# A change to a kernel

A Trainium2 kernel in Tile. Each change is traced through the code before it is run; then its result is given, and at the end why.

## The inputs

From the reference program:

~~~python
D_MODEL = 1024
BATCH = 1
SEQ = 128
DEPTH = 2
DEC_BATCH = 1
DEC_SEQ = 256
PAST_LEN = 128
GRID_W = 64
N_MIXERS = 2
N_ATTN_LAYERS = (DEPTH + 1) // 2
N_GMLP_LAYERS = DEPTH // 2
N_HEADS = 16
HEAD_DIM = D_MODEL // N_HEADS
NA_ROWS = 8
NA_COLS = 16
Q_BLOCK = 128
CHUNK = 128
GMLP_WIDTH = 2 * D_MODEL
GMLP_GROUPS = 16
GMLP_GROUP_DIM = GMLP_WIDTH // GMLP_GROUPS
FFN_DIM = 2816
CONV_W = 3
EPS = 1e-6
kernel_name = 'hybrid_natten_gmlp_diffusion_step'
_drawn_inputs = setup_inputs
def setup_inputs(seed: int = 0) -> dict:
    key = jax.random.key(seed)
    ks = jax.random.split(key, 24)
    D, E, F, G = D_MODEL, GMLP_WIDTH, FFN_DIM, GMLP_GROUPS
    nrm = jax.random.normal
    return {
        'x_prompt': nrm(ks[0], (BATCH, SEQ, D), jnp.float32),
        'x_sample': nrm(ks[1], (DEC_BATCH, DEC_SEQ, D), jnp.float32),
        'cache_k': nrm(ks[2], (DEC_BATCH, N_ATTN_LAYERS, N_HEADS, PAST_LEN, HEAD_DIM), jnp.float32),
        'cache_v': nrm(ks[3], (DEC_BATCH, N_ATTN_LAYERS, N_HEADS, PAST_LEN, HEAD_DIM), jnp.float32),
        'c': nrm(ks[4], (DEC_BATCH, D), jnp.float32),
        'c_ctx': nrm(ks[5], (D,), jnp.float32),
        'w_ada': nrm(ks[6], (DEPTH, D, 6 * D), jnp.float32) * D ** -0.5,
        'b_ada': nrm(ks[7], (DEPTH, 6 * D), jnp.float32) * 0.01,
        'norm_mix_g': 1.0 + 0.02 * nrm(ks[8], (DEPTH, D), jnp.float32),
        'norm_ffn_g': 1.0 + 0.02 * nrm(ks[9], (DEPTH, D), jnp.float32),
        'norm_final_g': 1.0 + 0.02 * nrm(ks[10], (D,), jnp.float32),
        'w_qkv': nrm(ks[11], (N_ATTN_LAYERS, D, 3 * D), jnp.float32) * D ** -0.5,
        'w_attn_out': nrm(ks[12], (N_ATTN_LAYERS, D, D), jnp.float32) * D ** -0.5,
        'rpb': 0.2 * nrm(ks[13], (N_ATTN_LAYERS, N_HEADS, 2 * NA_ROWS - 1, 2 * NA_COLS - 1), jnp.float32),
        'w_gmlp_in': nrm(ks[14], (N_GMLP_LAYERS, D, 2 * E), jnp.float32) * D ** -0.5,
        'g_gmlp_v': 1.0 + 0.02 * nrm(ks[15], (N_GMLP_LAYERS, E), jnp.float32),
        'w_spatial': nrm(ks[16], (N_GMLP_LAYERS, G, CHUNK, CHUNK), jnp.float32) * CHUNK ** -0.5,
        'b_spatial': 1.0 + 0.01 * nrm(ks[17], (N_GMLP_LAYERS, G, CHUNK), jnp.float32),
        'w_gmlp_out': nrm(ks[18], (N_GMLP_LAYERS, E, D), jnp.float32) * E ** -0.5,
        'w_ffn_up': nrm(ks[19], (DEPTH, D, 2 * F), jnp.float32) * D ** -0.5,
        'w_ffn_conv': nrm(ks[20], (DEPTH, CONV_W, 2 * F), jnp.float32) * CONV_W ** -0.5,
        'b_ffn_conv': 0.01 * nrm(ks[21], (DEPTH, 2 * F), jnp.float32),
        'w_ffn_down': nrm(ks[22], (DEPTH, F, D), jnp.float32) * F ** -0.5,
    }
def setup_inputs(seed=0):
    import zlib
    import numpy as np
    out = dict(_drawn_inputs(seed))
    spreads = {}
    factors = {'norm_mix_g': 3.261,
     'norm_ffn_g': 2.982,
     'norm_final_g': 24.02,
     'rpb': 22.872,
     'g_gmlp_v': 186.898,
     'b_spatial': 200.0,
     'b_ffn_conv': 7.213,
     'cache_k': 8.0,
     'cache_v': 8.0}
    for name, (base, spread) in spreads.items():
        noise = np.random.default_rng([zlib.crc32(name.encode()), seed]).standard_normal(out[name].shape)
        drawn = base * np.exp(spread * noise) if base else spread * noise
        out[name] = __import__('jax').numpy.asarray(drawn.astype(out[name].dtype))
    for name, factor in factors.items():
        out[name] = (out[name] * factor).astype(out[name].dtype)
    return out
~~~

## The kernel

This version passes the check below.

~~~python
from contextlib import ExitStack
import concourse.bass as bass
import concourse.tile as tile
from concourse import mybir
from concourse.masks import make_identity
from concourse._compat import with_exitstack
F32 = mybir.dt.float32
F32R = mybir.dt.float32r
BF16 = mybir.dt.bfloat16
AF = mybir.ActivationFunctionType
ALU = mybir.AluOpType
AX = mybir.AxisListType
P = 128
D = 1024
KD = D // P
NPR = 128
NSA = 256
NT = NPR + NSA
GROUPS = ((0, 0, NPR), (1, NPR, NT))
HD = 64
NPAIR = 8
E2 = 2048
NG = 16
FF = 2816
KF = FF // P
EPS = 1e-6
FAR = 1e30
SM, CM, GM, SF, CF, GF = range(6)
O_MIXG, O_FFNG, O_FIN, O_GV, O_CW, O_CB = 0, 16, 32, 40, 56, 320
NPRM = 408
ADA_BUFS = 4
@with_exitstack
def backbone(ctx: ExitStack, tc: tile.TileContext, x_in, cond_in, condr_in, b_ada_in, prm_in,
             ckT_in, cv_in, wsT_in, bs_in, rpb_in, w_ada, w_ada0, w_adaT, w_qk, w_v, w_o, w_gu, w_gv,
             w_gout, w_up, w_down, y_out, skT_out, sv_out):
    nc = tc.nc
    PSUM = bass.MemoryType.PSUM
    cst = ctx.enter_context(tc.tile_pool(name="cst", bufs=1))
    stg = ctx.enter_context(tc.tile_pool(name="stg", bufs=3))
    whp = ctx.enter_context(tc.tile_pool(name="whp", bufs=5))
    wlp = ctx.enter_context(tc.tile_pool(name="wlp", bufs=5))
    adp = ctx.enter_context(tc.tile_pool(name="adp", bufs=ADA_BUFS))
    hp = ctx.enter_context(tc.tile_pool(name="hp", bufs=1))
    tmp = ctx.enter_context(tc.tile_pool(name="tmp", bufs=1))
    ps_mm = ctx.enter_context(tc.tile_pool(name="ps_mm", bufs=3, space=PSUM))
    ps_sc = ctx.enter_context(tc.tile_pool(name="ps_sc", bufs=2, space=PSUM))
    ps_ta = ctx.enter_context(tc.tile_pool(name="ps_ta", bufs=1, space=PSUM))
    ps_tb = ctx.enter_context(tc.tile_pool(name="ps_tb", bufs=1, space=PSUM))
    ps_ad = ctx.enter_context(tc.tile_pool(name="ps_ad", bufs=1, space=PSUM))
    def bank(pool):
        return pool.tile([P, 512], F32, name="bank", tag="bank")
    written = tc.manual_schedule(engines={mybir.EngineType.PE, mybir.EngineType.Activation,
                                          mybir.EngineType.DVE, mybir.EngineType.SP})
    written.__enter__()
    xs = [wlp.tile([P, D], F32R, name="lo", tag="lo").bitcast(F32) for _ in range(3)]
    for b in range(3):
        (nc.sync, nc.scalar)[b % 2].dma_start(xs[b], x_in[b])
    x = [cst.tile([P, NT], F32, name=f"x{k}") for k in range(KD)]
    cond = cst.tile([P, KD, 2], F32, name="cond")
    nc.gpsimd.dma_start(cond, cond_in)
    b_ada = cst.tile([P, 2, 48], F32, name="b_ada")
    nc.gpsimd.dma_start(b_ada, b_ada_in)
    prm = cst.tile([P, NPRM], F32, name="prm")
    nc.gpsimd.dma_start(prm, prm_in)
    zero = cst.tile([P, 1], F32, name="zero")
    nc.vector.memset(zero, 0.0)
    nc.scalar.activation(zero, zero, AF.Silu)
    fill = cst.tile([P, 512], BF16, name="fill")
    nc.vector.memset(fill, 1.0)
    cond_s = cst.tile([P, KD, 32], F32, name="cond_s")
    nc.vector.memset(cond_s, 0.0)
    ident = cst.tile([P, P], F32, name="ident")
    make_identity(nc, ident)
    ones = cst.tile([P, P], F32, name="ones")
    nc.vector.memset(ones, 1.0)
    mhalf = cst.tile([P, 4], F32, name="mhalf")
    nc.vector.memset(mhalf, -0.5)
    def col(o):
        return prm[:, o:o + 1]
    def load(src, ahead=0):
        a, b = src.shape[1], src.shape[2]
        n = a * b
        st = stg.tile([P, 1024], F32, name="st", tag="st")
        hi = whp.tile([P, 1024], F32R, name="hi", tag="hi")
        nc.sync.dma_start(st[:, :n].rearrange("p (a b) -> p a b", b=b), src)
        lo = wlp.tile([P, 1024], F32R, name="lo", tag="lo")
        with tc.high_priority(ahead):
            nc.scalar.copy(hi[:, :n], st[:, :n])
            nc.vector.tensor_tensor(lo[:, :n], st[:, :n], hi[:, :n].bitcast(F32), ALU.subtract)
        return (hi[:, :n].rearrange("p (a b) -> p a b", b=b),
                lo[:, :n].rearrange("p (a b) -> p a b", b=b))
    def mac(out, a, b, start, stop):
        nc.tensor.matmul(out, a[0], b[0], start=start, stop=False)
        nc.tensor.matmul(out, a[0], b[1], start=False, stop=False)
        nc.tensor.matmul(out, a[1], b[0], start=False, stop=stop)
    def split(hi, lo, src):
        nc.scalar.copy(hi, src)
        nc.vector.tensor_tensor(lo, src, hi.bitcast(F32), ALU.subtract)
    mods = [cst.tile([P, 6, KD, 2], F32, name=f"mod{l}") for l in range(2)]
    def gain(l, pc, ks):
        g = (O_MIXG if pc == CM else O_FFNG) + 8 * l
        n = ks.stop - ks.start
        nc.vector.scalar_tensor_tensor(
            mods[l][:, pc, ks], mods[l][:, pc, ks], 1.0,
            prm[:, g + ks.start:g + ks.stop].unsqueeze(2).to_broadcast([P, n, 2]),
            ALU.add, ALU.mult)
    def ada_load(f, late=False):
        w = []
        for hf in range(2):
            st = adp.tile([P, D], F32, name="adw", tag="adw")
            if late:
                nc.vector.memset(st[:, 0:1], 0.0)
            w.append(st.rearrange("p (a b) -> p a b", b=256))
            nc.sync.dma_start(w[hf], w_ada0[f, hf])
        return w
    def ada_products(w):
        pa = bank(ps_ad)
        for kk in range(4):
            for hf in range(2):
                for q in range(2):
                    j = 2 * hf + q
                    nc.tensor.matmul(pa[32 * j:32 * j + 32, 0:P], cond_s[:, 4 * hf + kk, :],
                                     w[hf][:, kk, P * q:P * q + P], start=(kk == 0),
                                     stop=(kk == 3), tile_position=(0, 32 * j))
        sb = tmp.tile([P, 256], F32, name="ada_sb", tag="ada_sb")
        nc.scalar.copy(sb[:, :P], pa[:, :P])
        return sb
    def ada_turned(f, sb, tp):
        nc.tensor.transpose(tp[:, :P], sb[:, :P], ident)
        t = tp[:, :P].rearrange("p (h q r) -> p h q r", h=2, r=32)
        m = mods[0][:, 0:2, f]
        nc.vector.tensor_tensor(m, t[:, 0, :, 0:2],
                                b_ada[:, 0, 0:16].rearrange("p (q k) -> p q k", q=2)[:, :, f]
                                .unsqueeze(2).to_broadcast([P, 2, 2]), ALU.add)
        nc.vector.tensor_tensor(m, m, t[:, 1, :, 0:2], ALU.add)
        gain(0, CM, slice(f, f + 1))
    class Ada:
        def __init__(self):
            order = [(0, GM), (0, SF), (0, CF)]
            self.todo = [(l, pc, k) for l, pc in order for k in range(KD)]
            self.ready = []
            self.pa = self.done = None
        def load(self, n):
            for _ in range(n):
                if len(self.ready) == ADA_BUFS or not self.todo:
                    return
                l, pc, k = self.todo.pop(0)
                t = adp.tile([P, D], F32, name="adw", tag="adw")
                nc.sync.dma_start(t, w_ada[k * P:(k + 1) * P, (pc - GM) * D:(pc - GM + 1) * D])
                self.ready.append((l, pc, k, t))
        def run(self, n):
            for _ in range(n):
                if not self.ready:
                    self.load(1)
                self.one(*self.ready.pop(0))
        def one(self, l, pc, k, t):
            self.flush()
            if k == 0:
                self.pa = bank(ps_ad)
            for j in range(4):
                nc.tensor.matmul(self.pa[32 * j:32 * j + 32, 0:256], cond_s[:, k, :],
                                 t[:, 256 * j:256 * j + 256], start=(k == 0),
                                 stop=(k == KD - 1), tile_position=(0, 32 * j))
            if k == KD - 1:
                sb = tmp.tile([P, 256], F32, name="ada_sb", tag="ada_sb")
                nc.scalar.copy(sb, self.pa[:, 0:256])
                self.done = (l, pc, sb)
        def flush(self):
            if self.done is None:
                return
            l, pc, sb = self.done
            self.done = None
            tp = bank(ps_tb)
            for b in range(2):
                nc.tensor.transpose(tp[:, b * P:(b + 1) * P], sb[:, b * P:(b + 1) * P], ident)
            m = mods[l][:, pc]
            nc.vector.tensor_tensor(
                m.rearrange("p (j b) c -> p j b c", b=2),
                tp[:, 0:256].rearrange("p (b j r) -> p j b r", b=2, r=32)[:, :, :, 0:2],
                b_ada[:, l, pc * 8:pc * 8 + 8].rearrange("p (j b) -> p j b", b=2)
                .unsqueeze(3).to_broadcast([P, 4, 2, 2]), ALU.add)
            if pc == CF:
                gain(l, pc, slice(0, KD))
    ada = Ada()
    class AdaV:
        def __init__(self):
            self.cs = self.junk = None
            def both(l, p, q):
                return [(l, pc, k) for k in range(KD) for pc in (p, q)]
            def one(l, p):
                return [(l, p, k) for k in range(KD)]
            self.todo = (both(1, SM, CM)[:8]
                         + [t for k in range(KD) for t in ((0, GF, k), both(1, SM, CM)[8 + k])]
                         + one(1, GM) + both(1, SF, CF) + one(1, GF))
        def start(self, pool):
            self.cs = [pool.tile([P, D], F32, name=f"cs{c}") for c in range(2)]
            self.junk = pool.tile([P, D], BF16, name="junk")
            for c in range(2):
                nc.sync.dma_start(self.cs[c], condr_in[c:c + 1, :].partition_broadcast(P))
                nc.scalar.activation(self.cs[c], self.cs[c], AF.Silu)
        def run(self, n):
            for _ in range(n):
                l, pc, k = self.todo.pop(0)
                t = adp.tile([P, D], F32, name="adw", tag="adw")
                nc.sync.dma_start(t, w_adaT[l, pc, k])
                m = mods[l][:, pc, k]
                for c in range(2):
                    tc.keep_in_program_order(nc.vector.tensor_tensor_reduce(
                        self.junk, t, self.cs[c], 1.0, 0.0, ALU.mult, ALU.add, m[:, c:c + 1]))
                nc.vector.tensor_scalar(m, m, b_ada[:, l, pc * 8 + k:pc * 8 + k + 1], None, ALU.add)
                if pc in (CM, CF):
                    gain(l, pc, slice(k, k + 1))
    ada_v = AdaV()
    def mod(l, pc, k, c):
        return mods[l][:, pc, k, c:c + 1]
    sq = {}
    def square(k, tag="t384", apart=True):
        sq["last"] = None
        if k == 0:
            sq["acc"] = tmp.tile([P, NT], F32, name="sqacc", tag="sqacc")
            nc.scalar.activation(sq["acc"], x[k], AF.Square)
            return
        t = tmp.tile([P, NT], F32, name="t384", tag=tag, bufs=2 if tag == "t384" else 1)
        nc.scalar.activation(t, x[k], AF.Square)
        if k < KD - 1 or not apart:
            nc.vector.tensor_tensor(sq["acc"], sq["acc"], t, ALU.add)
        else:
            sq["last"] = t
    def sums(pin=False, between=None):
        ss = bank(ps_tb)
        srcs = [src for src in (sq["acc"], sq["last"]) if src is not None]
        for i, src in enumerate(srcs):
            if i and between is not None:
                between()
            for b in range(3):
                mm = nc.tensor.matmul(ss[:, 2 * b:2 * b + 2], src[:, b * P:(b + 1) * P], ones[:, 0:2],
                                 start=(i == 0 and b == 0), stop=(i == len(srcs) - 1 and b == 2))
                if pin:
                    tc.keep_in_program_order(mm)
        return ss
    def inverse(ss):
        v = tmp.tile([P, 4], F32, name="rv", tag="rv", bufs=2)
        return rsqrt(ss[:, 0:6].rearrange("p (b c) -> p b c", c=2)[:, :, 0], v[:, 0:3], 1.0 / D)
    def rms():
        return spread(inverse(sums()))
    def spread(r):
        R = bank(ps_tb)
        for b in range(3):
            mm = nc.tensor.matmul(R[:, b * P:(b + 1) * P], r[:, b:b + 1].to_broadcast([P, P]), ident,
                                  start=True, stop=True)
        return R
    def rsqrt(src, v, scale):
        n = v.shape[1]
        nc.vector.tensor_scalar(v, src, scale, EPS, ALU.mult, ALU.add)
        y = tmp.tile([P, 4], F32, name="ry", tag="ry", bufs=2)[:, :n]
        nc.gpsimd.tensor_tensor(y, v, mhalf[:, :n], ALU.pow)
        t = tmp.tile([P, 4], F32, name="rt", tag="rt", bufs=2)[:, :n]
        nc.vector.tensor_tensor(t, y, y, ALU.mult)
        nc.vector.scalar_tensor_tensor(t, t, -0.5, v, ALU.mult, ALU.mult)
        r = tmp.tile([P, 4], F32, name="rr", tag="rr", bufs=2)[:, :n]
        nc.vector.scalar_tensor_tensor(r, t, 1.5, y, ALU.add, ALU.mult)
        return r
    hhi = hp.tile([P, KD, NT + 2], F32R, name="hhi")
    hlo = hp.tile([P, KD, NT + 2], F32R, name="hlo")
    def modulated(l, shift, scale, k, R):
        u = tmp.tile([P, NT], F32, name="t384", tag="t384", bufs=2)
        for c, a, b in GROUPS:
            nc.vector.scalar_tensor_tensor(u[:, a:b], x[k][:, a:b], mod(l, scale, k, c),
                                           R[:, a:b], ALU.mult, ALU.mult)
            nc.scalar.activation(hhi[:, k, a:b], u[:, a:b], AF.Identity,
                                 bias=mod(l, shift, k, c))
            nc.vector.scalar_tensor_tensor(hlo[:, k, a:b], u[:, a:b], mod(l, shift, k, c),
                                           hhi[:, k, a:b].bitcast(F32),
                                           ALU.add, ALU.subtract)
    def early(nxt, k):
        l, shift, scale = nxt
        split(hhi[:, k, NT:], hlo[:, k, NT:], mods[l][:, shift, k])
        for c, a, b in GROUPS:
            g = mod(l, scale, k, c)
            nc.scalar.activation(hhi[:, k, a:b], x[k][:, a:b], AF.Copy, scale=g)
            nc.vector.scalar_tensor_tensor(hlo[:, k, a:b], x[k][:, a:b], g,
                                           hhi[:, k, a:b].bitcast(F32), ALU.mult, ALU.subtract)
    def norm_first(nxt, units):
        w = [load(u) for u in units]
        Rp = rms()
        R = tmp.tile([P, NT], F32, name="R0", tag="R0")
        nc.scalar.copy(R, Rp[:, :NT])
        ps = [bank(q) for q in (ps_mm, ps_mm, ps_sc, ps_ta)[:len(w)]]
        for k in range(KD):
            for wi, p in zip(w, ps):
                mac(p[:, :NT + 2], wsel(wi, k, slice(0, P)), h(k, slice(0, NT + 2)),
                    k == 0, k == KD - 1)
        for k in range(KD):
            modulated(*nxt, k, R)
        return ps, R
    def late(ps, R, wkp):
        t = wkp.tile([P, NT], F32, name="lt", tag="lt")
        c = wkp.tile([P, 2], F32, name="lc", tag="lc")
        nc.vector.tensor_tensor(t, ps[:, :NT], R, ALU.mult)
        nc.vector.tensor_copy(c, ps[:, NT:NT + 2])
        return t, c
    def h(k, s=slice(0, NT)):
        return hhi[:, k, s], hlo[:, k, s]
    def residual(l, gate, m, ps, nxt=None):
        for c, a, b in GROUPS:
            nc.vector.scalar_tensor_tensor(x[m][:, a:b], ps[:, a:b], mod(l, gate, m, c),
                                           x[m][:, a:b], ALU.mult, ALU.add)
        square(m, apart=nxt is None)
        if nxt is not None:
            early(nxt, m)
        if l == 1 and gate == GF:
            nc.scalar.activation(x[m], x[m], AF.Copy, scale=col(O_FIN + m))
    def wsel(w, k, s):
        return w[0][:, k, s], w[1][:, k, s]
    def attention(pool, wkp):
        mask = pool.tile([P, 64], F32, name="mask")
        nc.gpsimd.memset(mask, 0.0)
        for rr in range(2):
            mk = mask[64 * rr:64 * rr + 64]
            nc.gpsimd.affine_select(out=mk[:, 0:48], in_=mk[:, 0:48], pattern=[[1, 48]],
                                    compare_op=ALU.is_ge, fill=FAR, base=8,
                                    channel_multiplier=-1)
            nc.gpsimd.affine_select(out=mk[:, 16:64], in_=mk[:, 16:64], pattern=[[-1, 48]],
                                    compare_op=ALU.is_ge, fill=FAR, base=7 - 16,
                                    channel_multiplier=1)
        V = pool.tile([P, 3, D], F32, name="V")
        cv = pool.tile([P, D], F32, name="cv")
        ohi = [pool.tile([P, NT], F32R, name=f"ohi{t}") for t in range(NPAIR)]
        olo = [pool.tile([P, NT], F32R, name=f"olo{t}") for t in range(NPAIR)]
        acc = [bank(q) for q in (ps_mm, ps_mm, ps_mm, ps_sc, ps_sc, ps_ta)]
        idle = bank(ps_ad)
        def busy(n, o):
            for _ in range(n):
                nc.tensor.matmul(o, fill[:, 0:P], fill, start=True, stop=True)
        def v_load(k):
            st = stg.tile([P, 1024], F32, name="st", tag="st")
            nc.sync.dma_start(st, w_v[k])
            return st
        def v_high(st):
            hi = whp.tile([P, 1024], F32R, name="hi", tag="hi")
            lo = wlp.tile([P, 1024], F32R, name="lo", tag="lo")
            nc.scalar.copy(hi, st)
            return st, hi, lo
        def v_low(w, a=0, b=1024):
            st, hi, lo = w
            nc.vector.tensor_tensor(lo[:, a:b], st[:, a:b], hi[:, a:b].bitcast(F32), ALU.subtract)
        def shaped(k, R, between=None):
            u = tmp.tile([P, NT], F32, name="t384", tag="t384", bufs=2)
            for c, a, b in GROUPS:
                nc.vector.scalar_tensor_tensor(u[:, a:b], x[k][:, a:b], mod(0, CM, k, c),
                                               R[:, a:b], ALU.mult, ALU.mult)
                nc.scalar.activation(hhi[:, k, a:b], u[:, a:b], AF.Identity, bias=mod(0, SM, k, c))
            if between is not None:
                between()
            for c, a, b in GROUPS:
                nc.vector.scalar_tensor_tensor(hlo[:, k, a:b], u[:, a:b], mod(0, SM, k, c),
                                               hhi[:, k, a:b].bitcast(F32), ALU.add, ALU.subtract)
        def turn_x(k, o, bs):
            for b in bs:
                nc.tensor.transpose(o[:, b * P:b * P + P], xs[b][:, k * P:k * P + P], ident)
        def copy_x(k, o):
            (nc.scalar.copy if k % 2 else nc.vector.tensor_copy)(x[k], o[:, :NT])
        aw = {0: ada_load(0)}
        st = [v_load(0)]
        busy(8, idle)
        ssq = tmp.tile([P, 4], F32, name="ssq", tag="ssq")
        junk = whp.tile([P, D], F32R, name="hi", tag="hi").bitcast(F32)
        for b in range(3):
            if b == 1:
                jv = whp.tile([P, D], F32R, name="hi", tag="hi").bitcast(F32)
                nc.vector.tensor_tensor_reduce(jv, xs[b], xs[b], 1.0, 0.0, ALU.mult, ALU.add, ssq[:, b:b + 1])
            else:
                nc.scalar.activation(junk, xs[b], AF.Square, accum_out=ssq[:, b:b + 1])
            for k in range(6):
                turn_x(k, acc[k], (b,))
            busy(1, idle)
        nc.scalar.activation(cond_s[:, :, 0:2], cond, AF.Silu)
        aw[1] = ada_load(1, True)
        st.append(v_load(1))
        r = rsqrt(ssq[:, 0:3], tmp.tile([P, 4], F32, name="rv", tag="rv", bufs=2)[:, 0:3], 1.0 / D)
        for k in range(6):
            copy_x(k, acc[k])
        busy(4, idle)
        Rp = spread(r)
        sb = ada_products(aw.pop(0))
        aw[2] = ada_load(2)
        st.append(v_load(2))
        for k in (6, 7):
            turn_x(k, acc[k - 2], range(3))
        w = v_high(st.pop(0))
        ada_turned(0, sb, acc[5][:, NT:512])
        shaped(0, Rp, lambda: v_low(w, 0, 512))
        R = tmp.tile([P, NT], F32, name="R0", tag="R0")
        nc.scalar.copy(R, Rp[:, :NT])
        for k in (6, 7):
            copy_x(k, acc[k - 2])
        v_low(w, 512, 1024)
        busy(5, acc[3])
        def v_part(k, w, parts):
            hl = [p.rearrange("p (a b) -> p a b", b=D) for p in w[1:]]
            for half, b in parts:
                mac(acc[3 * half + b], h(k, slice(b * P, (b + 1) * P)),
                    (hl[0][:, 0, 512 * half:512 * half + 512], hl[1][:, 0, 512 * half:512 * half + 512]),
                    k == 0, k == KD - 1)
        def v_out(half):
            for b in range(3):
                (nc.scalar.copy if b != 1 else nc.vector.tensor_copy)(
                    V[:, b, 512 * half:512 * half + 512], acc[3 * half + b])
        parts = [(half, b) for half in range(2) for b in range(3)]
        for k in range(KD - 1):
            if k:
                w2 = v_high(st.pop(0))
                v_low(w2)
            v_part(k, w, parts[:1])
            sb = ada_products(aw.pop(k + 1))
            if k + 3 < KD:
                aw[k + 3] = ada_load(k + 3)
                st.append(v_load(k + 3))
            v_part(k, w, parts[1:2])
            ada_turned(k + 1, sb, bank(ps_tb))
            if not k:
                w2 = v_high(st.pop(0))
            shaped(k + 1, R, None if k else lambda: v_low(w2))
            v_part(k, w, parts[2:])
            w = w2
        allm = slice(0, P)
        HS = (slice(0, HD), slice(HD, P))
        KPARTS = ((V[:, 1], 0), (cv, 256), (V[:, 2], 512))
        def weights():
            for t in range(NPAIR):
                yield w_qk[1, t]
                yield w_qk[0, t]
            yield from (w_o[m] for m in range(KD))
        coming = weights()
        staged, units = [], []
        def fetch():
            src = next(coming, None)
            if src is None:
                return
            st = stg.tile([P, 1024], F32, name="st", tag="st")
            nc.sync.dma_start(st.rearrange("p (a b) -> p a b", b=P), src)
            staged.append(st)
        def ready():
            st = staged.pop(0)
            hi = whp.tile([P, 1024], F32R, name="hi", tag="hi")
            lo = wlp.tile([P, 1024], F32R, name="lo", tag="lo")
            split(hi, lo, st)
            fetch()
            units.append(tuple(p.rearrange("p (a b) -> p a b", b=P) for p in (hi, lo)))
        def products():
            w, p = units.pop(0), bank(ps_mm)
            for k in range(KD):
                mac(p[:, :NT], wsel(w, k, allm), h(k), k == 0, k == KD - 1)
            return p
        def cache(t):
            kT = wkp.tile([P, 512], F32, name="kT", tag="kT", bufs=1)
            nc.sync.dma_start(kT[:, 256:384], ckT_in[:, t, :])
            return kT
        def keys(t, kT, p):
            nc.scalar.copy(kT[:, 0:256], p[:, 0:256])
            nc.scalar.copy(kT[:, 384:512], p[:, 256:384])
            nc.gpsimd.dma_start(skT_out[:, t, :], kT[:, 0:NPR])
            k = [wkp.tile([P, 512], F32R, name=n, tag=n) for n in ("khi", "klo")]
            split(*k, kT)
            return k
        def queries(p):
            q = [wkp.tile([P, NT], F32R, name=n, tag=n) for n in ("qhi", "qlo")]
            s = -HD ** -0.5
            nc.scalar.activation(q[0], p[:, :NT], AF.Copy, scale=s)
            nc.vector.scalar_tensor_tensor(q[1], p[:, :NT], s, q[0].bitcast(F32), ALU.mult, ALU.subtract)
            return q
        bt = pool.tile([P, 2, 5, P], F32, name="bt")
        nc.gpsimd.memset(bt[:, :, 1], 0.0)
        nc.gpsimd.memset(bt[:, :, 3], 0.0)
        def bias_load(t):
            btr = wkp.tile([P, 2, 219], F32, name="btr", tag="btr", bufs=1)
            for rr in range(2):
                nc.sync.dma_start(
                    btr[64 * rr:64 * rr + 64],
                    bass.AP(rpb_in.tensor, rpb_in.offset + 2 * t * 465 + (5 - rr) * 31 - 48,
                            [[1, 64], [465, 2], [1, 219]]))
            return btr
        def bias(btr):
            for hh in range(2):
                v = btr[:, hh]
                slots = bass.AP(v.tensor, v.offset, [v.ap[0], (62, 3), (31, 2), (1, 64)])
                nc.vector.tensor_tensor(
                    bt[:, hh, 0::2].rearrange("p g (j c) -> p g j c", j=2),
                    mask.unsqueeze(1).unsqueeze(1).to_broadcast([P, 3, 2, 64]),
                    slots[:, :, :, ::-1], ALU.subtract)
        def scores(b, q, k, sc):
            for cols, qs, ks in ((slice(0, NT), NPR + b * P, slice(NPR, 512)),
                                 (slice(NT, 512), 0, slice(0, NPR)))[:2 - b]:
                for i, (qp, kp) in enumerate(((0, 0), (0, 1), (1, 0))):
                    for hh in range(2):
                        nc.tensor.matmul(sc[hh][:, cols], q[qp][HS[hh], qs:qs + P], k[kp][HS[hh], ks],
                                         start=i == 0, stop=i == 2)
        def exps(b, sc, pr, pc):
            st = wkp.tile([P, 3, 4], F32, name="st", tag="st", bufs=4)
            for hh in range(2):
                nc.vector.tensor_tensor_reduce(
                    sc[hh][:, :NT], sc[hh][:, :NT],
                    bt[:, hh, 2 - 2 * b:5 - 2 * b].rearrange("p g c -> p (g c)"),
                    1.0, 3e38, ALU.add, ALU.min, st[:, 0, hh:hh + 1])
            todo = [(pr[hh][:, b], sc[hh][:, :NT]) for hh in range(2)]
            if b == 0:
                for hh in range(2):
                    nc.vector.tensor_reduce(st[:, 0, 2 + hh:3 + hh], sc[hh][:, NT:512], AX.X, ALU.min)
                    todo.append((pc[hh], sc[hh][:, NT:512]))
            for i, (dst, src) in enumerate(todo):
                nc.scalar.activation(dst, src, AF.Exp, bias=st[:, 0, i:i + 1], scale=-1.0,
                                     accum_out=st[:, 1, i:i + 1])
            return st, [dst for dst, _ in todo]
        def normalized(st, ps):
            nc.vector.reciprocal(st[:, 2, :len(ps)], st[:, 1, :len(ps)])
            for i, p in enumerate(ps):
                nc.vector.tensor_scalar(p, p, st[:, 2, i:i + 1], None, ALU.mult)
        def turn(pr, pc):
            ta, tb = bank(ps_ta), bank(ps_tb)
            for g in range(3):
                for b in range(2):
                    o = g * 256 + b * P
                    nc.tensor.transpose((ta[:, o:o + P] if g < 2 else tb[:, o - 512:o - 512 + P]),
                                        pr[:, b, g * P:g * P + P], ident)
            nc.tensor.transpose(tb[:, 256:384], pc, ident)
            return ta, tb
        def turned(hh, two):
            pT = wkp.tile([P, 896], F32, name="pT", tag=f"pT{hh}", bufs=1)
            nc.scalar.copy(pT[:, 0:512], two[0])
            nc.scalar.copy(pT[:, 512:896], two[1][:, :384])
            return pT
        def values(t, pT, pool=ps_mm):
            pv = bank(pool)
            def part(hh, cols, vv, o, n, start, stop):
                nc.tensor.matmul(pv[64 * hh:64 * hh + 64, cols], vv[:, P * t + 64 * hh:P * t + 64 * hh + 64],
                                 pT[hh][:, o:o + n], start=start, stop=stop, tile_position=(0, 64 * hh))
            for i, (vv, o) in enumerate(KPARTS):
                for hh in range(2):
                    part(hh, slice(NPR, NT), vv, o, 256, i == 0, i == 2)
            for hh in range(2):
                part(hh, slice(0, NPR), V[:, 0], 768, 128, True, True)
            split(ohi[t], olo[t], pv[:, :NT])
        for _ in range(3):
            fetch()
        kT, btr = cache(0), bias_load(0)
        nc.sync.dma_start(cv, cv_in)
        ada.load(3)
        ready()
        v_part(KD - 1, w, parts[:3])
        v_out(0)
        v_part(KD - 1, w, parts[3:])
        ready()
        v_out(1)
        nc.gpsimd.dma_start(sv_out, V[:, 0, :])
        p = products()
        K = keys(0, kT, p)
        p = products()
        ready()
        bias(btr)
        Q = queries(p)
        old = None
        for t in range(NPAIR):
            last = t == NPAIR - 1
            pr = [wkp.tile([P, 2, NT], F32, name="pr", tag="pr", bufs=4) for _ in range(2)]
            pc = [wkp.tile([P, NPR], F32, name="pc", tag="pc", bufs=4) for _ in range(2)]
            sc = [bank(ps_sc) for _ in range(2)]
            scores(0, Q, K, sc)
            if not last:
                kT, btr = cache(t + 1), bias_load(t + 1)
            e = exps(0, sc, pr, pc)
            if old is not None:
                two = turn(*old[0])
            normalized(*e)
            if old is not None:
                pT = [turned(0, two)]
            if not last:
                p = products()
            ready()
            sc = [bank(ps_mm if last else ps_sc) for _ in range(2)]
            scores(1, Q, K, sc)
            if last:
                ada.run(3)
            else:
                K = keys(t + 1, kT, p)
            e = exps(1, sc, pr, pc)
            if old is not None:
                pT.append(turned(1, turn(*old[1])))
            normalized(*e)
            if not last:
                p = products()
                ready()
                bias(btr)
                Q = queries(p)
                if old is not None:
                    values(t - 1, pT)
                ada.run(3)
                ada.load(3)
                old = [(pr[hh], pc[hh]) for hh in range(2)]
        out = {}
        def output(m, ks, pool=None):
            if m not in out:
                out[m] = (units.pop(0), bank(pool))
            for k in ks:
                mac(out[m][1][:, :NT], wsel(out[m][0], k, allm), (ohi[k], olo[k]), k == 0, k == KD - 1)
        output(0, range(6), ps_mm)
        ready()
        values(6, pT, ps_sc)
        output(1, range(6), ps_sc)
        ready()
        pT = [turned(0, turn(pr[0], pc[0]))]
        output(0, (6,))
        output(1, (6,))
        pT.append(turned(1, turn(pr[1], pc[1])))
        output(2, range(7), ps_mm)
        ready()
        values(7, pT)
        output(3, range(7), ps_sc)
        ada.flush()
        for m in range(4):
            output(m, (7,))
            residual(0, GM, m, out[m][1], (0, SF, CF))
            if m == 1:
                ready()
        written.__exit__(None, None, None)
        for m in range(4, KD):
            output(m, range(KD), ps_mm if m % 2 else ps_sc)
            if m < KD - 2:
                ready()
            residual(0, GM, m, out[m][1], (0, SF, CF))
    def conv(l, i, ps, wkp, tag):
        t = wkp.tile([P, NT], F32, name=tag, tag=tag)
        cw = [col(O_CW + (l * 3 + j) * 44 + i) for j in range(3)]
        nc.scalar.activation(t, ps[:, :NT], AF.Identity, bias=col(O_CB + l * 44 + i), scale=cw[1])
        for _, a, b in GROUPS:
            nc.vector.scalar_tensor_tensor(t[:, a + 1:b], ps[:, a:b - 1], cw[0], t[:, a + 1:b],
                                           ALU.mult, ALU.add)
            nc.vector.scalar_tensor_tensor(t[:, a:b - 1], ps[:, a + 1:b], cw[2], t[:, a:b - 1],
                                           ALU.mult, ALU.add)
        return t
    def ffn(l, pool, wkp, fill):
        ahi = [pool.tile([P, NT], F32R, name=f"ahi{i}") for i in range(KF)]
        alo = [pool.tile([P, NT], F32R, name=f"alo{i}") for i in range(KF)]
        allm = slice(0, P)
        def gate(i, pg, pv):
            g = conv(l, i, pg, wkp, "cg")
            v = conv(l, KF + i, pv, wkp, "cv")
            nc.scalar.activation(g, g, AF.Silu)
            nc.vector.tensor_tensor(g, g, v, ALU.mult)
            nc.scalar.copy(ahi[i], g)
            nc.vector.tensor_tensor(alo[i], g, ahi[i].bitcast(F32), ALU.subtract)
        order = [j for i in range(KF) for j in (i, KF + i)]
        ps, R = norm_first((l, SF, CF), [w_up[l, j] for j in order[:4]])
        def joined(p):
            t, c = late(p, R, wkp)
            for i, a, b in GROUPS:
                nc.scalar.activation(t[:, a:b], t[:, a:b], AF.Identity, bias=c[:, i:i + 1])
            return t
        for i in range(2):
            gate(i, joined(ps[2 * i]), joined(ps[2 * i + 1]))
        for n, j in enumerate(order[4:], 4):
            i = n // 2
            w = load(w_up[l, j], 50)
            ps.append(bank(ps_mm if i % 2 == 0 else ps_sc))
            for k in range(KD):
                mac(ps[n][:, :NT], wsel(w, k, allm), h(k), k == 0, k == KD - 1)
            if n % 2:
                gate(i, ps[n - 1], ps[n])
                if fill and 5 <= i < 21 and i % 2:
                    ada_v.run(1)
        for m in range(KD):
            ada_v.run(2 if fill else 1)
            ps = bank(ps_mm if m % 2 else ps_sc)
            for k0, kn in ((0, 8), (8, 8), (16, 6)):
                w = load(w_down[l, m, :, k0:k0 + kn, :])
                for kk in range(kn):
                    k = k0 + kk
                    mac(ps[:, :NT], wsel(w, kk, allm), (ahi[k], alo[k]), k == 0, k == KF - 1)
            residual(l, GF, m, ps, (1, SM, CM) if l == 0 else None)
    def gmlp(pool, wkp):
        vn = [pool.tile([P, 3, 512], F32, name="vn", tag="q", bufs=5) for _ in range(4)]
        bst = pool.tile([P, 3, 4, 6], F32, name="bst")
        mv = pool.tile([P, 3, 2], F32, name="mv")
        mhi = [pool.tile([P, NT], F32R, name=f"mhi{g}") for g in range(NG)]
        mlo = []
        ps, R = norm_first((1, SM, CM), [w_gu[g] for g in range(4)])
        us = []
        for g in range(4):
            t, c = late(ps[g], R, wkp)
            u = pool.tile([P, NT], F32, name=f"u{g}")
            for i, a, b in GROUPS:
                nc.scalar.activation(u[:, a:b], t[:, a:b], AF.Gelu_apprx_tanh, bias=c[:, i:i + 1])
            us.append(u)
        for q in range(4):
            acc = [bank(ps_mm) for _ in range(3)]
            for s in range(4):
                w = load(w_gv[q, s])
                for kk in range(2):
                    k = 2 * s + kk
                    for b in range(3):
                        mac(acc[b], h(k, slice(b * P, (b + 1) * P)), wsel(w, kk, slice(0, 512)),
                            k == 0, k == KD - 1)
            ada_v.run(3)
            for b in range(3):
                d = vn[q][:, b, :]
                nc.scalar.activation(d, acc[b], AF.Gelu_apprx_tanh)
                nc.vector.bn_stats(bst[:, b, q, :], d)
        for b in range(3):
            nc.vector.bn_aggr(mv[:, b, :], bst[:, b])
        rstd = rsqrt(mv[:, :, 1], tmp.tile([P, 4], F32, name="rv", tag="rv", bufs=2)[:, 0:3], 1.0)
        for q in range(4):
            for b in range(3):
                d = vn[q][:, b, :]
                nc.vector.tensor_scalar(d, d, mv[:, b, 0:1], rstd[:, b:b + 1],
                                        ALU.subtract, ALU.mult)
        allm = slice(0, P)
        def u_part(g):
            w = load(w_gu[g])
            pu = bank(ps_mm)
            for k in range(KD):
                mac(pu[:, :NT], wsel(w, k, allm), h(k), k == 0, k == KD - 1)
            u = wkp.tile([P, NT], F32, name="u", tag="u", bufs=2)
            nc.scalar.activation(u, pu[:, :NT], AF.Gelu_apprx_tanh)
            us.append(u)
        u_part(4)
        for g in range(NG):
            if g % 2 == 0:
                ws = wkp.tile([P, 2, P], F32, name="ws", tag="ws")
                nc.sync.dma_start(ws, wsT_in[:, g:g + 2, :])
                bs = wkp.tile([P, 2, P], F32, name="bs", tag="bs")
                nc.sync.dma_start(bs, bs_in[g:g + 2, :].partition_broadcast(P))
            u = us[g]
            pm = bank(ps_sc)
            for b in range(3):
                nc.tensor.matmul(pm[:, b * P:b * P + P], vn[g // 4][:, b, (g % 4) * P:(g % 4) * P + P],
                                 ws[:, g % 2, :], start=True, stop=True)
            m = wkp.tile([P, 3, P], F32, name="m", tag="m")
            nc.vector.scalar_tensor_tensor(
                m, pm[:, :NT].rearrange("p (b c) -> p b c", c=P), col(O_GV + g),
                bs[:, g % 2, :].unsqueeze(1).to_broadcast([P, 3, P]), ALU.mult, ALU.add)
            m2 = m.rearrange("p b c -> p (b c)")
            nc.vector.tensor_tensor(m2, m2, u, ALU.mult)
            if g % 4 == 0:
                lo4 = pool.tile([P, 4, NT], F32R, name="mlo", tag="q", bufs=5)
            mlo.append(lo4[:, g % 4, :])
            split(mhi[g], mlo[g], m2)
            if 4 < g + 1 < NG:
                u_part(g + 1)
            if g > 3 and g % 2:
                ada_v.run(1)
        for m in range(KD):
            if m < 6:
                ada_v.run(1)
            ps = bank(ps_mm if m % 2 else ps_sc)
            for k0 in (0, 8):
                w = load(w_gout[m, :, k0:k0 + 8, :])
                for kk in range(KD):
                    k = k0 + kk
                    mac(ps[:, :NT], wsel(w, kk, allm), (mhi[k], mlo[k]), k == 0, k == NG - 1)
            residual(1, GM, m, ps, (1, SF, CF))
    with tc.tile_pool(name="att", bufs=1) as pool, tc.tile_pool(name="attw", bufs=2) as wkp:
        attention(pool, wkp)
    csp = ctx.enter_context(tc.tile_pool(name="cs", bufs=1))
    ada_v.start(csp)
    with tc.tile_pool(name="ffn0", bufs=1) as pool, tc.tile_pool(name="ffn0w", bufs=2) as wkp:
        ffn(0, pool, wkp, True)
    with tc.tile_pool(name="gm", bufs=1) as pool, tc.tile_pool(name="gmw", bufs=2) as wkp:
        gmlp(pool, wkp)
    with tc.tile_pool(name="ffn1", bufs=1) as pool, tc.tile_pool(name="ffn1w", bufs=2) as wkp:
        ffn(1, pool, wkp, False)
    with tc.tile_pool(name="fin", bufs=1) as pool:
        turned = [[bank(q) for q in two] for two in ((ps_ta, ps_ad), (ps_sc, ps_sc), (ps_mm, ps_mm))]
        def turn(ks):
            for k in ks:
                for b in range(3):
                    o = (k % 4) * P
                    tc.keep_in_program_order(nc.tensor.transpose(
                        turned[b][k // 4][:, o:o + P], x[k][:, b * P:(b + 1) * P], ident))
        r = inverse(sums(True, lambda: turn(range(3))))
        turn(range(3, KD))
        for b in range(3):
            for half in range(2):
                y = pool.tile([P, 512], F32, name=f"y{b}{half}")
                if half:
                    nc.scalar.activation(y, turned[b][half], AF.Copy, scale=r[:, b:b + 1])
                else:
                    nc.vector.tensor_scalar(y, turned[b][half], r[:, b:b + 1], None, ALU.mult)
                (nc.sync, nc.scalar)[half].dma_start(y_out[b, :, 512 * half:512 * half + 512], y)
def _layout(inp):
    import numpy as np
    A = {n: np.asarray(a) for n, a in inp.items()}
    def feat(a):
        a = a.reshape(a.shape[:-1] + (a.shape[-1] // P, P))
        return np.moveaxis(a, -1, 0)
    xx = np.concatenate([A["x_prompt"][0], A["x_sample"][0]], axis=0)
    cond = feat(np.stack([A["c_ctx"], A["c"][0]])).transpose(0, 2, 1)
    prm = np.concatenate([
        feat(A["norm_mix_g"]).reshape(P, -1), feat(A["norm_ffn_g"]).reshape(P, -1),
        feat(A["norm_final_g"]), feat(A["g_gmlp_v"][0]),
        feat(A["w_ffn_conv"]).reshape(P, -1), feat(A["b_ffn_conv"]).reshape(P, -1)], axis=1)
    ckT = A["cache_k"][0, 0].reshape(NPAIR, 2, P, HD).transpose(1, 3, 0, 2).reshape(P, NPAIR, P)
    cv = A["cache_v"][0, 0].transpose(1, 0, 2).reshape(P, D)
    wsT = A["w_spatial"][0].transpose(2, 0, 1)
    def units(w):
        k, m = w.shape
        return w.reshape(k // P, P, m // P, P).transpose(2, 1, 0, 3)
    w_qkv, w_gin, w_ada = A["w_qkv"][0], A["w_gmlp_in"][0], A["w_ada"]
    w_ada0 = w_ada[0, :, :2 * D].reshape(2, 4, P, 2, KD, P).transpose(4, 0, 2, 1, 3, 5)
    w_adaT = w_ada.reshape(2, D, 6, KD, P).transpose(0, 2, 3, 4, 1)
    return {
        "x": xx.reshape(3, P, D), "cond": cond, "condr": np.stack([A["c_ctx"], A["c"][0]]),
        "b_ada": feat(A["b_ada"]), "prm": prm, "ckT": ckT, "cv": cv,
        "wsT": wsT, "bs": A["b_spatial"][0], "rpb": A["rpb"][0, :, :, ::-1], "w_ada": w_ada[0, :, 2 * D:5 * D],
        "w_ada0": w_ada0.reshape(KD, 2, P, 4, 256), "w_adaT": w_adaT,
        "w_qk": units(w_qkv[:, :2 * D]).reshape(2, NPAIR, P, KD, P),
        "w_v": w_qkv[:, 2 * D:].reshape(KD, P, 2, 512),
        "w_o": units(A["w_attn_out"][0]),
        "w_gu": units(w_gin[:, :E2]),
        "w_gv": w_gin[:, E2:].reshape(4, 2, P, 4, 512).transpose(3, 0, 2, 1, 4),
        "w_gout": units(A["w_gmlp_out"][0]),
        "w_up": np.stack([units(w) for w in A["w_ffn_up"]]),
        "w_down": np.stack([units(w) for w in A["w_ffn_down"]]),
    }
_OUTS = (("y", (3, P, D)), ("skT", (P, NPAIR, NPR)), ("sv", (P, D)))
def kernel(**inputs):
    import numpy as np
    import concourse.bacc as bacc
    from concourse.bass_utils import run_bass_kernel_spmd
    nc = bacc.Bacc("TRN2", target_bir_lowering=False, num_devices=1)
    arrays, args = {}, []
    for name, a in _layout(inputs).items():
        a = np.ascontiguousarray(a)
        arrays[f"in_{name}"] = a
        args.append(nc.dram_tensor(f"in_{name}", a.shape, mybir.dt.from_np(a.dtype),
                                   kind="ExternalInput").ap())
    for name, shape in _OUTS:
        args.append(nc.dram_tensor(f"out_{name}", shape, F32, kind="ExternalOutput").ap())
    with tile.TileContext(nc) as tc:
        backbone(tc, *args)
    r = run_bass_kernel_spmd(nc, [arrays], core_ids=[0]).results[0]
    y = r["out_y"].reshape(NT, D)
    sk = r["out_skT"].reshape(2, HD, NPAIR, NPR).transpose(2, 0, 3, 1).reshape(1, 1, 16, NPR, HD)
    sv = r["out_sv"].reshape(NPR, 16, HD).transpose(1, 0, 2).reshape(1, 1, 16, NPR, HD)
    return (np.ascontiguousarray(y[:NPR])[None], np.ascontiguousarray(y[NPR:])[None],
            np.ascontiguousarray(sk), np.ascontiguousarray(sv))
~~~

## The check

Each version is built for the chip and then run in the instruction-level simulator with its race detector on. The run must end, and the outputs must be finite and agree with the reference within bounds. A version can fail by a data race, a semaphore race, a deadlock, NaN or inf, wrong values, a read of memory that it has not written, or a refusal by the build. The simulator fills memory that was never written with NaN and refuses most reads of bytes that still belong to an earlier tile. Tile gives a tile its slot at its first write; tiles of one tag take their slots in the order in which the code first writes them, while other ready work may be reordered; a deadlock over slots is found when the kernel is built.

## Change 1, to the kernel above

~~~diff
--- before.py
+++ after.py
@@ -332,8 +332,10 @@
         def busy(n, o):
             for _ in range(n):
                 nc.tensor.matmul(o, fill[:, 0:P], fill, start=True, stop=True)
-        def v_load(k):
+        def v_load(k, late=False):
             st = stg.tile([P, 1024], F32, name="st", tag="st")
+            if late:
+                nc.vector.memset(st[:, 0:1], 0.0)
             nc.sync.dma_start(st, w_v[k])
             return st
         def v_high(st):
@@ -361,7 +363,6 @@
         def copy_x(k, o):
             (nc.scalar.copy if k % 2 else nc.vector.tensor_copy)(x[k], o[:, :NT])
         aw = {0: ada_load(0)}
-        st = [v_load(0)]
         busy(8, idle)
         ssq = tmp.tile([P, 4], F32, name="ssq", tag="ssq")
         junk = whp.tile([P, D], F32R, name="hi", tag="hi").bitcast(F32)
@@ -374,28 +375,26 @@
             for k in range(6):
                 turn_x(k, acc[k], (b,))
             busy(1, idle)
+        st = [v_load(0, True)]
         nc.scalar.activation(cond_s[:, :, 0:2], cond, AF.Silu)
+        r = rsqrt(ssq[:, 0:3], tmp.tile([P, 4], F32, name="rv", tag="rv", bufs=2)[:, 0:3], 1.0 / D)
         aw[1] = ada_load(1, True)
         st.append(v_load(1))
-        r = rsqrt(ssq[:, 0:3], tmp.tile([P, 4], F32, name="rv", tag="rv", bufs=2)[:, 0:3], 1.0 / D)
-        for k in range(6):
-            copy_x(k, acc[k])
-        busy(4, idle)
-        Rp = spread(r)
+        copy_x(0, acc[0])
+        copy_x(1, acc[1])
         sb = ada_products(aw.pop(0))
         aw[2] = ada_load(2)
         st.append(v_load(2))
-        for k in (6, 7):
-            turn_x(k, acc[k - 2], range(3))
         w = v_high(st.pop(0))
+        Rp = spread(r)
         ada_turned(0, sb, acc[5][:, NT:512])
         shaped(0, Rp, lambda: v_low(w, 0, 512))
         R = tmp.tile([P, NT], F32, name="R0", tag="R0")
         nc.scalar.copy(R, Rp[:, :NT])
-        for k in (6, 7):
-            copy_x(k, acc[k - 2])
         v_low(w, 512, 1024)
-        busy(5, acc[3])
+        for k in range(2, 6):
+            copy_x(k, acc[k])
+        busy(6, acc[0])
         def v_part(k, w, parts):
             hl = [p.rearrange("p (a b) -> p a b", b=D) for p in w[1:]]
             for half, b in parts:
@@ -421,7 +420,12 @@
             if not k:
                 w2 = v_high(st.pop(0))
             shaped(k + 1, R, None if k else lambda: v_low(w2))
-            v_part(k, w, parts[2:])
+            v_part(k, w, parts[2:4])
+            if k < 2:
+                o = bank(ps_tb)
+                turn_x(6 + k, o, range(3))
+                copy_x(6 + k, o)
+            v_part(k, w, parts[4:])
             w = w2
         allm = slice(0, P)
         HS = (slice(0, HD), slice(HD, P))
~~~

### Trace

1. The diff, in order.
- `v_load(k, late=False)`: an optional DVE `memset(st[:, 0:1], 0.0)` ahead of the DMA into a `st` tile (pool `stg`, 3 slots).
- The first `st = [v_load(0)]` is deleted and reappears after the square/transposes loop as `v_load(0, True)`.
- `rsqrt` moves ahead of `ada_load(1, True)`.
- Copies of `acc[0]` and `acc[1]` stay early. Copies 2 to 5 move behind `shaped(0, …)`. `busy(4, idle)` goes, and `busy(5, acc[3])` becomes `busy(6, acc[0])`.
- `spread(r)` (bank of `ps_tb`) moves behind `ada_products` and `v_high`.
- `turn_x` and `copy_x` for k = 6, 7 leave `acc[4]`, `acc[5]` and go into loop trips k = 0 and 1, on a new `bank(ps_tb)` (1 slot), between `parts[2:4]` and `parts[4:]`. This touches the lifetime of `xs` (pool `wlp`, tag `lo`, 5 slots).

2. The late load. The DVE memset writes column 0 of the F32 tile, then `nc.sync.dma_start(st, w_v[k])` writes all 1024 columns. It is a write after write on one tile, which Tile orders by semaphore, and the DMA covers the whole tile. The list order is still 0, 1, 2, so `st.pop(0)` yields st0 before the loop, st1 at k=0 and st2 at k=1. Slots: three tiles for three slots. `v_load(3)` at k=0 takes st0's slot, and st0's last reader `v_low(w, 512, 1024)` stands before the loop. Closed.

3. SP is held to written order by `manual_schedule`. Can the delayed DMA block something the DVE memset needs? SP runs xs[0], xs[2], two `ada_load(0)` DMAs, then st0. The DVE work before the memset is the square of xs[1], which the scalar queue loads. Nothing the memset needs follows st0 on SP. `ada_load(2)` waits for `ada_products` of `aw[0]` on PE, which needs `cond_s` and `ada_load(0)`, both earlier. Closed.

4. `rsqrt` moved up: it reads `ssq[:, 0:3]`, written by ACT for b = 0 and 2 and by DVE for b = 1, all in the loop above. `mhalf` is memset before. GpSimd does the pow on SBUF only. `r` keeps its `rr` slot until `spread`; there is no second `rsqrt` in between. Closed.

5. PSUM contents. x0..x5 lie in `acc[0..5]`, columns 0:384. `ada_turned(0, sb, acc[5][:, NT:512])` now writes columns 384:512 while x5 is not yet copied. Does the transpose damage x5? The Trainium skill's PSUM page says that the start flag clears bits over the bank, not data, and bytes not written keep their data. The transpose writes 128 fp32 columns, 384 to 511, within the 2 KiB bank. x5 survives until `copy_x(5, acc[5])`. Engine accesses to this one bank are serialized by Tile's bank tracking, so DVE's read of the turned columns and ACT's copy do not collide. Closed.

6. `busy(6, acc[0])` overwrites 512 columns of `acc[0]`. Its x0 was read by `copy_x(0, acc[0])`, earlier in the code, and Tile holds the PE write behind that read. Then `v_part(0, w, parts[:1])` opens `acc[0]` with start true, so the junk is replaced. `acc[1]` was copied early, `acc[2..5]` by `range(2, 6)`, all before `v_part` writes them. The four slices `[:1]`, `[1:2]`, `[2:4]`, `[4:]` cover six parts once each.

7. Who writes x before each read? `shaped(0)` reads x[0], copied on DVE earlier; `shaped(1)` at k=0 reads x[1], copied on ACT. x[2] to x[5] are copied before the loop. `shaped(6)` runs at k=5 and `shaped(7)` at k=6; x[6] is copied at k=0 and x[7] at k=1. No read comes early.

8. `ps_ad`: `idle` is last written by `busy(1, idle)` in the b loop and has no reader, so `ada_products`' `pa` can take the single slot. `ps_tb`: first Rp, released by `shaped(0)` and the copy to `R`, both before the loop. Then at k=0: tile of `ada_turned(1)`, then `o`; at k=1: tile of `ada_turned(2)`, then `o`; from k=2 one tile a trip. `o` has columns 0:384 written by three transposes and exactly 0:384 read.

9. k=0 on each engine. PE: parts[:1], ada products, part (0,1), transpose, parts[2:4], `turn_x(6)`, parts[4:]. `turn_x(6)` waits for DVE's reads of the `ada_turned(1)` bank; those come early in DVE's trip and need only the transpose. DVE then does `v_low(w2)`, which needs ACT's `v_high` copy, then `copy_x(6)`. No cycle.

10. Slots of tag `lo`: xs[0..2] take three, w0's lo the fourth, w1's lo (k=0) the fifth. At k=1 `v_low(w2)` writes the sixth lo. Previously xs was finished before the loop; now xs is read by `turn_x(7, …)` at k=1, later in the code. Is there a cycle? Suppose the sixth had to have an xs slot: DVE's `v_low(w2)` would wait for PE's `turn_x(7)`. That needs the `ps_tb` slot of `ada_turned(2)`, whose release needs DVE adds written behind `v_low(w2)`. This would close a loop.

11. Does the sixth need an xs slot? The slots come from a free pool at first write, not from a fixed turn. w0's lo is read by the `v_part(0, …)` calls only; the last, `parts[4:]`, stands at the end of trip 0, before anything of k=1 on PE. By step 9 PE reaches it without any DVE work of k=1. So w0's slot comes free and the sixth lo takes it. DVE proceeds, `ada_turned(2)` drains, `turn_x(7)` runs, and xs is released. At k=2 the seventh lo has three xs slots or w1's. Closed, with one slot free at that point.

12. Tag `hi`: junk, jv, w0, w1, w2 make five; w3 at k=2 takes a released one. No change in count. `adw`: four slots, pairs 0 and 1, then pair 2 after `ada_products` of pair 0. Unchanged.

13. Remaining orders before the loop. PE: `ada_products`, `spread`, transpose of `sb`, `busy(6)`. ACT: Silu, `copy_x(1)`, `sb` copy, `hi` copy, shaped, `R`, copies 3 and 5. DVE: `copy_x(0)`, adds into mods, shaped with `v_low` between, second `v_low`, copies 2 and 4. Each wait points to an earlier item; `spread` needs `r`, finished on DVE before `copy_x(0)`. New operands are legal: DVE or ACT reads fp32 PSUM, PE writes it.

14. Weighing: no wrong value, unwritten read or bank conflict was found. The riskiest new access is `turn_x(7, …)` at k=1, which keeps all three xs slots held while `v_low(w2)` wants a sixth `lo`. It closes through `v_part(k, w, parts[4:])` at k=0, which frees w0's lo. The forecast is a pass, with a slot deadlock at build as the remaining doubt.

Verdict before the run: it passes the check (chance of passing: 73 in 100).

### Result

The version passed the check. It also gave the right result on a Trainium2 chip.

## Why change 1 passed

A near version deadlocked:

~~~text
DeadlockException: Deadlock detected!
Tile bank_240 (needed by I-241, InstMatmult from kernel.py::122) is waiting for a slot of tag 'bank' (without tag= or offset=, a tile's tag is its name) of pool 'ps_ad' (bufs=1); all of that tag's slots are held by bank_177.
Tile adw_259 (needed by I-260, InstDMACopy from kernel.py::114) is waiting for a slot of tag 'adw' (without tag= or offset=, a tile's tag is its name) of pool 'adp' (bufs=4); all of that tag's slots are held by adw_178, adw_180, adw_230, adw_233.
If the tiles on a line above must be live at the same time, raise bufs= for their tag or give some of them another tag.
  line 842, in kernel: with tile.TileContext(nc) as tc:
~~~

From that version to this one:

~~~diff
--- before.py
+++ after.py
@@ -387,5 +387,4 @@
         st.append(v_load(2))
         w = v_high(st.pop(0))
-        busy(1, idle)
         Rp = spread(r)
         ada_turned(0, sb, acc[5][:, NT:512])
~~~

The change puts `sb = ada_products(aw.pop(0))` ahead of `Rp = spread(r)` and drops `busy(4, idle)`; `pa` and `idle` both use the single slot of `ps_ad`. `idle = bank(ps_ad)` holds that slot until its last access. In this version that access is `busy(1, idle)` in the `b` loop, ahead of `ada_products`. The later filler is `busy(6, acc[0])`, on another bank.

The near version has one more line, `busy(1, idle)`, between `v_high` and `Rp = spread(r)`, behind `ada_products`. PE is under `manual_schedule`, so the first matmul into `pa` must issue before that filler, yet `pa` can have no slot until the filler has run. In the message `bank_240` is likely `pa` and `bank_177` likely `idle`.

The second line follows from it: `adw_259` is likely the first tile of `ada_load(2)`, and `adw_178` and `adw_180` likely the first pair, which only the blocked products release; `adw_230` and `adw_233` are likely the second pair.

The unedited kernel was safe because `busy(4, idle)` stood before `ada_products`. The deciding rule, that a slot is kept until its tile's last access, is shown by the message together with `bufs=1` in the code.

The trace in hindsight. Step 8 decided it: `idle` is last written in the `b` loop, before `ada_products`, so the one `ps_ad` slot comes free. The near message confirms that this place breaks when a later `idle` access is added. The last step ranked `turn_x(7, …)` at k=1 as riskiest, because of the sixth `lo` tile; the pass closes that doubt, and step 11 gives the reason: `v_part(k, w, parts[4:])` at k=0 frees w0's `lo`. The recounts hold: three `xs` tiles and two `lo` tiles fill five slots, and parts of 1, 1, 2 and 2 make six. No step rested on a left-out line.

To carry over. When work is moved across filler matmuls on a queue held to written order, check that the last access to a tile of a one-slot PSUM pool stands before the first write of that pool's next tile.
